# Transformer forward pass with convolution, attention and feed-forward blocks

A Trainium2 kernel in Tile, and a series of changes to it. Each change is traced through the code, then its result is given.

The kernel keeps eight [128, 512] residual tiles `x[k]` in SBUF and sends them through convolution, memory attention, feed-forward and head attention blocks. Each fp32 operand of `mm3` is split into a high and a low part, and `mm3` adds three TensorE products per step into a PSUM bank, with TensorE work kept in program order. `gemm_steps` is a generator, so other phases run part of a product stream between their own steps through `run` and `drain`. `Norm.then` holds evacuations back until `spread` has produced `nrm.b`. Tile pools with fixed slot counts and tracked reads and writes order DMA, TensorE, VectorE, ScalarE and GpSimd.

## The inputs

The reference program's inputs, by name, type and shape:

~~~text
x: float32 [1, 512, 1024]
mem: float32 [1, 256, 1024]
norm_mix_g: float32 [2, 1024]
norm_mem_g: float32 [2, 1024]
norm_memsrc_g: float32 [2, 1024]
norm_ff_g: float32 [2, 1024]
mem_wq: float32 [2, 1024, 1024]
mem_wk: float32 [2, 1024, 1024]
mem_wv: float32 [2, 1024, 1024]
mem_wo: float32 [2, 1024, 1024]
ff_w1: float32 [2, 1024, 4096]
ff_w2: float32 [2, 4096, 1024]
conv_pw1_w: float32 [1, 1024, 2048]
conv_pw1_b: float32 [1, 2048]
conv_dw_w: float32 [1, 31, 1024]
conv_dw_b: float32 [1, 1024]
conv_ln_g: float32 [1, 1024]
conv_ln_b: float32 [1, 1024]
conv_pw2_w: float32 [1, 1024, 1024]
conv_pw2_b: float32 [1, 1024]
kv_norm_g: float32 [1024]
kvf_w: float32 [1024, 2064]
fgate_b: float32 [16]
fox_wq: float32 [1, 1024, 1024]
fox_wo: float32 [1, 1024, 1024]
final_norm_g: float32 [1024]
mix_norm_2: float32 [2, 1024]
ffn_norm_2: float32 [2, 1024]
final_norm_2: float32 [1024]
conv_w_in_2: float32 [1, 1024, 3072]
conv_kernel_2: float32 [1, 3, 1024]
conv_w_out_2: float32 [1, 1024, 1024]
attn_w_qkv_2: float32 [1, 1024, 3072]
attn_w_out_2: float32 [1, 1024, 1024]
rel_bias_2: float32 [32, 16]
ffn_w_gate_2: float32 [2, 1024, 2816]
ffn_w_up_2: float32 [2, 1024, 2816]
ffn_w_down_2: float32 [2, 2816, 1024]
~~~

## The kernel

This version passes the check below. Parts that the changes do not touch are left out, as marked.

~~~python
from contextlib import ExitStack
import math
import numpy as np
import concourse.bass as bass
import concourse.tile as tile
from concourse import mybir
F32 = mybir.dt.float32
F32R = mybir.dt.float32r
BF16 = mybir.dt.bfloat16
AF = mybir.ActivationFunctionType
OP = mybir.AluOpType
AX = mybir.AxisListType
P = 128
T = 512
D = 1024
KT = D // P
NT = T // P
FF1 = 4096
FF2 = 2816
TAPS = 31
BIG = 1.0e30
POOL_TAPS = 11
START_AHEAD = 2
JOBS_BEFORE, JOBS_SUMS, JOBS_SPREAD = 9, 12, 13
NORM_AT = (13, 18)
MEMORY_NORM_AT = (13, 2)
PLAN = ((8, 8), (8, 4), (8, 8), (16, 8), (16, 8), (16, 8), (8, 6), (16, 0))
PLAN_AHEAD = ((8, 8), (8, 8), (8, 8), (8, 8), (16, 8), (16, 8), (8, 6), (16, 0))
AHEAD = 8
BIAS_AHEAD = 3
FRACS = (0.4, 0.35, 0.25)
FIRST_FRACS = (0.55, 0.4, 0.05)
LAST_FRACS = (0.35, 0.4, 0.25)
GAIN_SRC = [
# ... lines 35 to 67 left out
def model_kernel(tc, a, c_mats, c_onehot, c_lnn, out):
    nc = tc.nc
    es = ExitStack()
    def pool(name, bufs=1, stack=None, **kw):
        return (stack or es).enter_context(tc.tile_pool(name=name, bufs=bufs, reuse_waits="tile", **kw))
    def matmul(*args, **kw):
        tc.keep_in_program_order(nc.tensor.matmul(*args, **kw))
    def transpose(*args):
        tc.keep_in_program_order(nc.tensor.transpose(*args))
    def pinned(ins):
        return tc.keep_in_program_order(ins)
    def drain(gen):
        for _ in gen:
            pass
    const = pool("const")
    wraw = pool("wraw")
    wsp = pool("wsp")
    dram = pool("dram", space=bass.MemoryType.DRAM)
    psum = {}
    def banks(g, s, t):
        if psum:
            psum["stack"].close()
        psum["stack"] = ExitStack()
        psum["pool"] = pool("ps", stack=psum["stack"], space=bass.MemoryType.PSUM)
        psum["bufs"] = {"g": g, "s": s, "t": t}
    def bank(tag="g"):
        return psum["pool"].tile([P, 512], F32, name="ps_" + tag, tag=tag, bufs=psum["bufs"][tag])
    banks(4, 2, 2)
    hp_all = pool("h", 16)
    mats = const.tile([P, 2 * P], F32, name="mats")
    nc.scalar.dma_start(mats, c_mats)
    ident = mats[:, 0:P]
    tri = mats[:, P : 2 * P]
    ones = const.tile([P, P], F32, name="ones")
    nc.vector.memset(ones, 1.0)
    mhalf = const.tile([P, 4], F32, name="mhalf")
    nc.vector.memset(mhalf, -0.5)
    x = [const.tile([P, T], F32, name=f"x{k}", tag=f"x{k}") for k in range(KT)]
    rows_total = sum(n for _, n in GAIN_SRC) * KT
    gcols = const.tile([P, rows_total], F32, name="gcols")
    gidx = {}
    def gain(name, i=0):
        c0 = gidx[name] + i * KT
        return gcols[:, c0 : c0 + KT]
    def load_weights(specs, nk=KT):
        raw = wraw.tile([P, KT, 256], F32, name="raw", tag="raw", bufs=3)
# ... lines 114 to 126 left out
    def split_weights(view, shape):
        slot = "ab"[turn[0] // 2 % 2]
        turn[0] += 1
        hi = wsp.tile(shape, F32R, name="whi", tag="whi" + slot, bufs=2)
        lo = wsp.tile(shape, F32R, name="wlo", tag="wlo" + slot, bufs=2)
        nc.scalar.copy(hi, view)
        nc.vector.tensor_tensor(lo, view, hi.bitcast(F32), op=OP.subtract)
        return hi, lo
    def mm3(acc, w, act, start, stop):
        matmul(acc, w[0], act[0], start=start, stop=False)
        matmul(acc, w[0], act[1], start=False, stop=False)
        matmul(acc, w[1], act[0], start=False, stop=stop)
    def prepare(specs, nk):
        raw = load_weights(specs, nk)
        return [split_weights(raw[:, 0:nk, i * P : (i + 1) * P], [P, nk, P]) for i in range(len(specs))]
    def gemm_steps(specs, acts, evac, first=False, norm=None):
        nk = len(acts)
        for c in range(0, len(specs), 2):
            w = prepare(specs[c : c + 2], nk)
            nm = len(w)
            acc = [bank("g") for _ in range(nm)]
            outer = c == 0 and first
            order = [(k, m) for k in range(nk) for m in range(nm)] if outer else [(k, m) for m in range(nm) for k in range(nk)]
            for k, m in order:
                mm3(acc[m], (w[m][0][:, k, :], w[m][1][:, k, :]), acts[k], k == 0, k == nk - 1)
                if k == nk - 1:
                    if norm is None:
                        evac(c + m, acc[m])
                    else:
                        norm.then(lambda i=c + m, b=acc[m]: evac(i, b))
                yield
    def run(gen, n):
        for _ in range(n):
            if next(gen, StopIteration) is StopIteration:
                return
    def gemm(*args, hooks=(), **kw):
        gen = gemm_steps(*args, **kw)
        at = 0
        for step, fn in hooks:
            run(gen, step - at)
            at = step
            fn()
        drain(gen)
    def cols(src, r0=0, c0=0, n=KT):
        return [(src, r0, c0 + m * P) for m in range(n)]
    def split_into(hi, lo, src):
        nc.scalar.copy(hi, src)
        nc.vector.tensor_tensor(lo, src, hi.bitcast(F32), op=OP.subtract)
    def split_act(ap, src, tag="a"):
        hi = ap.tile([P, T], F32R, name="ahi", tag=tag)
        lo = ap.tile([P, T], F32R, name="alo", tag=tag)
        split_into(hi, lo, src)
        return hi, lo
    def gained_act(ap, src, g, tag="a"):
        hi = ap.tile([P, T], F32R, name="ahi", tag=tag)
        lo = ap.tile([P, T], F32R, name="alo", tag=tag)
        nc.scalar.activation(hi, src, AF.Identity, scale=g)
        nc.vector.scalar_tensor_tensor(lo, src, g, hi.bitcast(F32), op0=OP.mult, op1=OP.subtract)
        return hi, lo
    class Stats:
        def __init__(self, pl=const):
            self.ssq = pl.tile([P, T], F32, name="ssq", tag="ssq")
            self.pl = pl
            self.n = 0
            self.ssq2 = None
        def add(self, src, split=False):
            if self.n == 0 or (split and self.n == 1):
                dst = self.ssq if self.n == 0 else self.pl.tile([P, T], F32, name="ssq2", tag="ssq2")
                if self.n == 1:
                    self.ssq2 = dst
            else:
                dst = const.tile([P, T], F32, name="sq", tag="sq", bufs=2)
            nc.scalar.activation(dst, src, AF.Square)
            if split and self.n >= 2 and self.n % 2:
                nc.vector.tensor_tensor(self.ssq2, self.ssq2, dst, op=OP.add)
            elif self.n and dst is not self.ssq2:
                nc.gpsimd.tensor_tensor(self.ssq, self.ssq, dst, op=OP.add)
            self.n += 1
# ... lines 205 to 213 left out
    def rsqrt_mean(sums, eps):
        n = sums.shape[1]
        ms = const.tile([P, n], F32, name="ms", tag=f"ms{n}", bufs=2)
        nc.vector.tensor_scalar(ms, sums, 1.0 / D, eps, op0=OP.mult, op1=OP.add)
        r = const.tile([P, n], F32, name="rtm", tag=f"rtm{n}", bufs=3)
        nc.gpsimd.tensor_tensor(r, ms, mhalf[:, 0:n], op=OP.pow)
        return r
    def across(r):
# ... lines 222 to 226 left out
        rb = const.tile([P, T], F32, name="rb", tag="rb", bufs=2)
        nc.scalar.copy(rb, b)
        return rb
    class Norm:
        def __init__(self, stats, eps=1e-6):
            self.stats, self.eps = stats, eps
            self.b, self.waiting = None, []
        def then(self, fn):
            if self.b is None:
                self.waiting.append(fn)
            else:
                fn()
        def sums(self):
            self.tm = rsqrt_mean(self.stats.column_sums(), self.eps)
        def spread(self):
            self.b = across(self.tm)
            for fn in self.waiting:
                fn()
            self.waiting = []
        def hooks(self, s0=NORM_AT[0], s1=NORM_AT[1]):
            return [(s0, self.sums), (s1, self.spread)]
# ... lines 248 to 251 left out
    grow = sp.tile([P, 5, P], F32, name="grow")
# ... lines 253 to 268 left out
    xtok = [sp.tile([P, D], F32, name="xt", tag="tok", bufs=6) for _ in range(NT)]
# ... lines 270 to 272 left out
    def gain_columns(b):
        c0 = 0 if b == 0 else 2 * KT + (b - 1) * P
        m = 2 * KT if b == 0 else min(P, rows_total - c0)
        tp = bank("t")
        transpose(tp[:, 0:m], grow[0:m, b, :], ident[0:m, 0:m])
        nc.scalar.copy(gcols[:, c0 : c0 + m], tp[:, 0:m])
    gain_columns(0)
    ssq_tok = const.tile([P, NT], F32, name="ssq_tok")
    for t in range(NT):
        junk = sp.tile([P, D], BF16, name="junk", tag="junk", bufs=1)
# ... lines 283 to 286 left out
    def normalised_column(k):
        b = bank("s")
        for t in range(NT):
            transpose(b[:, t * P : (t + 1) * P], xtok[t][:, k * P : (k + 1) * P], ident)
        h[k] = gained_act(hp_all, b, gain("norm_mix_g", 0)[:, k : k + 1])
# ... lines 292 to 294 left out
    def residual_load():
        for t in range(NT):
            xt = sp.tile([P, D], F32, name="xt", tag="tok", bufs=6)
            nc.sync.dma_start(xt, a["x"][0, t * P : (t + 1) * P, :])
            xt2.append(xt)
    def residual_column(k):
        b = bank("t")
        for t in range(NT):
            transpose(b[:, t * P : (t + 1) * P], xt2[t][:, k * P : (k + 1) * P], ident)
        nc.scalar.copy(x[k], b)
    pw1 = a["conv_pw1_w"][0]
    dw = gidx["conv_dw_w"]
    def other_gains():
        for b in range(1, 4):
            gain_columns(b)
    us, cv = [], []
    def early_gains():
        for l in loads[1:6]:
            nc.sync.dma_start(*l)
    def pointwise_pair(c, hooks=()):
        res = {}
        def evac(m, acc):
            if m == 0:
                t = cp.tile([P, T], F32, name="sg", tag="tmp", bufs=3)
                nc.scalar.activation(t, acc, AF.Sigmoid, bias=gain("conv_pw1_b", 1)[:, c : c + 1])
                res[0] = t
            else:
                nc.vector.scalar_tensor_tensor(
                    u[:, TAPS - 1 :], acc, gain("conv_pw1_b", 0)[:, c : c + 1], res[0], op0=OP.add, op1=OP.mult
                )
        u = cp.tile([P, TAPS - 1 + T], F32, name="u", tag="u", bufs=KT)
# ... lines 326 to 328 left out
    def depthwise(c):
        u = us[c]
        def tapw(j):
            return gcols[:, dw + j * KT + c : dw + j * KT + c + 1]
# ... lines 333 to 336 left out
        pa = cp.tile([P, T], F32, name="pa", tag="pa", bufs=2)
        for j in range(TAPS - POOL_TAPS, TAPS):
            if j == TAPS - POOL_TAPS:
                nc.scalar.activation(pa, u[:, j : j + T], AF.Identity, scale=tapw(j))
            else:
                pr = cp.tile([P, T], F32, name="pr", tag="pr", bufs=2)
# ... lines 343 to 347 left out
    mss = const.tile([P, 4], F32, name="mss")
    memT = []
    mtok = []
    def memory_load():
        nc.vector.memset(mss, 1.0)
        for t in range(2):
            mt = sp.tile([P, D], F32, name="mt", tag="tok", bufs=6)
            nc.sync.dma_start(mt, a["mem"][0, t * P : (t + 1) * P, :])
            junk = sp.tile([P, D], BF16, name="junk", tag="junk", bufs=1)
# ... lines 357 to 361 left out
    def memory_columns(k):
# ... lines 363 to 368 left out
        mT = cp.tile([P, 2, 256], F32, name="memT", tag="memT", bufs=4)
        nc.scalar.copy(mT, b)
        memT.append(mT)
    def memory_acts(l):
        res = []
        for k in range(KT):
            g = gain("norm_memsrc_g", l)[:, k : k + 1]
            if k % 2 == 0:
                hi = vp.tile([P, 2, 256], F32R, name="mhi", tag="mhl", bufs=8)
                lo = vp.tile([P, 2, 256], F32R, name="mlo", tag="mhl", bufs=8)
# ... lines 379 to 386 left out
    def memory_gained(l):
        res = []
        for k in range(KT):
            if k % 2 == 0:
                t = vp.tile([P, 2, 256], F32, name="mg", tag="mg", bufs=4)
# ... lines 392 to 396 left out
    def memory_kv(l, head, which, acts):
# ... lines 398 to 420 left out
        st = cp.tile([P, T], F32, name="kvst", tag="kvst", bufs=2)
        nc.scalar.copy(st, b)
        dt = dram.tile([P, T], F32, name=f"kv{l}{head}{which}", tag=f"kv{l}{head}{which}")
# ... lines 424 to 426 left out
    def memory_jobs(lo, hi):
        for i in range(lo, hi):
            l, hd, wh = jobs[i]
            memory_kv(l, hd, wh, macts[l])
    def first_columns():
        early_gains()
        for k in range(START_AHEAD):
            normalised_column(k)
# ... lines 435 to 476 left out
    def evac_pw2(m, acc):
        nc.vector.scalar_tensor_tensor(x[m], acc, gain("conv_pw2_b")[:, m : m + 1], x[m], op0=OP.add, op1=OP.add)
        st.add(x[m])
    gemm(cols(a["conv_pw2_w"][0]), h2, evac_pw2, first=True)
    start.close()
    def residual(st):
        def evac(m, acc):
            nc.vector.tensor_tensor(x[m], acc, x[m], op=OP.add)
            if st is not None:
                st.add(x[m])
        return evac
    def memory_attention(l, st):
        nrm = Norm(st)
        banks(3, 3, 2)
        with ExitStack() as s:
# ... lines 492 to 496 left out
            def head_q(hd):
                qs[hd] = []
                def evac(m, acc):
                    t = mp.tile([P, T], F32, name="t", tag="tmp", bufs=3)
                    nc.vector.scalar_tensor_tensor(t, acc, 1.0 / 16.0, nrm.b, op0=OP.mult, op1=OP.mult)
                    qs[hd].append(split_act(ap, t))
                return gemm_steps(cols(wq, 0, hd * 256, 2), h, evac, first=hd == 0, norm=nrm)
            def load_kv(hd):
                kv = {}
                for wh in "kv":
                    raw = mp.tile([P, 2, 256], F32, name="kvraw", tag="kvraw", bufs=2)
                    nc.sync.dma_start(raw.rearrange("p a b -> p (a b)"), kv_dram[l, hd, wh])
                    hi = mp.tile([P, 2, 256], F32R, name="kvhi", tag="kv", bufs=8)
                    lo = mp.tile([P, 2, 256], F32R, name="kvlo", tag="kv", bufs=8)
# ... lines 511 to 513 left out
            gen = head_q(0)
            run(gen, 1)
            kv = load_kv(0)
            run(gen, MEMORY_NORM_AT[0] - 1)
            nrm.sums()
            drain(gen)
            for hd in range(4):
                if hd:
                    kv = load_kv(hd)
                fill = head_q(hd + 1) if hd < 3 else gemm_steps(cols(wo), o[0:4], residual(None))
                q = qs[hd]
                es_ = []
                if hd == 0:
                    run(fill, MEMORY_NORM_AT[1])
                    nrm.spread()
                    run(fill, 6)
                for half in range(2):
                    sc = bank("s")
                    for i in range(2):
                        t = half * 2 + i
# ... lines 534 to 537 left out
                    nm = mp.tile([P, 2], F32, name="nm", tag="nm", bufs=4)
                    nc.vector.tensor_reduce(
                        nm, sc.rearrange("p (a b) -> p a b", a=2), axis=AX.X, op=OP.max, negate=True
                    )
                    e = mp.tile([P, T], F32, name="e", tag="e", bufs=3)
                    sm = mp.tile([P, 2], F32, name="sm", tag="sm", bufs=4)
                    for i in range(2):
                        nc.scalar.activation(
                            e[:, i * 256 : (i + 1) * 256], sc[:, i * 256 : (i + 1) * 256], AF.Exp,
                            bias=nm[:, i : i + 1], accum_out=sm[:, i : i + 1],
                        )
                    rs = mp.tile([P, 2], F32, name="rs", tag="rs", bufs=4)
                    nc.vector.reciprocal(rs, sm)
                    for i in range(2):
                        ev = e[:, i * 256 : (i + 1) * 256]
                        nc.gpsimd.tensor_scalar(ev, ev, rs[:, i : i + 1], 1.0, op0=OP.mult, op1=OP.mult)
                    es_.append(e)
                run(fill, 8 if hd else 4)
                pts = []
                for j in range(2):
                    pt = bank("t")
                    for t in range(NT):
                        c0 = (t % 2) * 256 + j * P
                        transpose(pt[:, t * P : (t + 1) * P], es_[t // 2][:, c0 : c0 + P], ident)
                    hi = mp.tile([P, T], F32R, name="phi", tag="p", bufs=4)
                    lo = mp.tile([P, T], F32R, name="plo", tag="p", bufs=4)
                    split_into(hi, lo, pt)
                    pts.append((hi, lo))
                run(fill, 8 if hd else 4)
                for m in range(2):
                    po = bank("s")
                    for j in range(2):
                        w = tuple(z[:, j, m * P : (m + 1) * P] for z in kv["v"])
                        mm3(po, w, pts[j], j == 0, j == 1)
                    o.append(split_act(ap, po))
                drain(fill)
            st2 = Stats()
            gemm(cols(wo, 4 * P), o[4:8], residual(st2), first=True)
        return st2
    def ff_sqrelu(l, st, last=None):
        nrm = Norm(st)
        with ExitStack() as s:
            ap = pool("fact", 22, s)
            fp = pool("fftmp", stack=s)
            h = [gained_act(hp_all, x[k], gain("norm_ff_g", l)[:, k : k + 1]) for k in range(KT)]
            st2 = Stats()
            for hc in range(FF1 // D):
                hid = []
                def evac(m, acc, hid=hid):
                    t = fp.tile([P, T], F32, name="t", tag="t", bufs=4)
                    nc.vector.scalar_tensor_tensor(t, acc, 0.0, nrm.b, op0=OP.max, op1=OP.mult)
                    u = fp.tile([P, T], F32, name="u", tag="u", bufs=4)
                    nc.scalar.activation(u, t, AF.Square)
                    hid.append(split_act(ap, u))
                gemm(cols(a["ff_w1"][l], 0, hc * D), h, evac, first=hc == 0, norm=nrm, hooks=nrm.hooks() if hc == 0 else ())
                final = hc == FF1 // D - 1
# ... lines 594 to 597 left out
    def swiglu(l, st, last=None, finish=None):
        nrm = Norm(st)
        banks(4, 2, 2)
        with ExitStack() as s:
            ap = pool("gact", 22, s)
            fp = pool("gtmp", stack=s)
            h = [gained_act(hp_all, x[k], gain("ffn_norm_2", l)[:, k : k + 1]) for k in range(KT)]
            st2 = Stats()
            wg, wu, wd = a["ffn_w_gate_2"][l], a["ffn_w_up_2"][l], a["ffn_w_down_2"][l]
            m0 = 0
            for n in (8, 8, 6):
                hid = []
                for j in range(n):
                    c = (m0 + j) * P
                    res = {}
                    def evac(m, acc, res=res, hid=hid):
                        if m == 0:
                            t = fp.tile([P, T], F32, name="t", tag="t", bufs=4)
                            nc.vector.tensor_tensor(t, acc, nrm.b, op=OP.mult)
                            g = fp.tile([P, T], F32, name="g", tag="g", bufs=4)
                            nc.scalar.activation(g, t, AF.Silu)
                            nc.gpsimd.tensor_tensor(g, g, nrm.b, op=OP.mult)
                            res[0] = g
                        else:
                            u = fp.tile([P, T], F32, name="u", tag="u", bufs=4)
                            nc.vector.tensor_tensor(u, acc, res[0], op=OP.mult)
                            hid.append(split_act(ap, u))
                    first = m0 + j == 0
                    gemm([(wg, 0, c), (wu, 0, c)], h, evac, first=first, norm=nrm, hooks=nrm.hooks() if first else ())
                final = m0 + n == FF2 // P
                n_cols = 6 if final and finish else KT
                gemm(cols(wd, m0 * P, 0, n_cols), hid, (last or residual(st2)) if final else residual(None), first=True)
                if n_cols < KT:
                    finish(cols(wd, m0 * P, n_cols * P, KT - n_cols), hid)
                m0 += n
        return st2
    def heads_attention(specs, fold, h, nrm, bias_of, hp, wo, prologue, ahead=0):
# ... lines 635 to 638 left out
        def tick():
            if pieces:
                pieces.pop(0)[1]()
        def flush(owner):
            while any(key == owner for key, fn in pieces):
                tick()
        def parts_of(owner, view, nk, width, f, cuts, pl, tag):
            w = []
            def gained(v, k0, n):
                ins = nc.gpsimd.tensor_tensor(
                    v, v, f[:, k0 : k0 + n].unsqueeze(2).to_broadcast([P, n, width]), op=OP.mult
                )
                if owner[1] > 0:
                    pinned(ins)
            def high(v, k0, n):
                if not w:
                    w.append(pl.tile([P, nk, width], F32R, name="whi", tag="whi" + tag, bufs=2))
                    w.append(pl.tile([P, nk, width], F32R, name="wlo", tag="wlo" + tag, bufs=2))
                nc.scalar.copy(w[0][:, k0 : k0 + n, :], v)
            def low(v, k0, n):
                nc.vector.tensor_tensor(
                    w[1][:, k0 : k0 + n, :], v, w[0][:, k0 : k0 + n, :].bitcast(F32), op=OP.subtract
                )
            n = nk // cuts
            for k0 in range(0, nk, n):
                v = view[:, k0 : k0 + n, :]
                for fn in (gained, high, low) if f is not None else (high, low):
                    pieces.append((owner, lambda fn=fn, v=v, k0=k0: fn(v, k0, n)))
            return w
        class KeysQueries:
            def __init__(self, pair):
                self.pair, self.at, self.w = pair, 0, {}
                self.raw = load_weights(
                    [(specs[z][0], 0, specs[z][1] + pair * P) for z in "kq"]
                )
                qk[pair] = {}
                self.weights(0)
            def weights(self, m):
                f = None if fold is None else fold["kq"[m]]
                self.w[m] = parts_of(
                    ("kq", self.pair, m), self.raw[:, :, m * P : (m + 1) * P], KT, P, f, 2, wsp, "a"
                )
            def evac(self, m, acc):
                t = hp.tile([P, T], F32, name="t", tag="tmp", bufs=3)
                nc.vector.scalar_tensor_tensor(t, acc, 1.0 if m == 0 else -0.125, nrm.b, op0=OP.mult, op1=OP.mult)
                hi = hp.tile([P, 2, T], F32R, name="qk", tag=("kh", "q")[m], bufs=(1, 2)[m])
                lo = hi if m else hp.tile([P, 2, T], F32R, name="kl", tag="kl", bufs=1)
                for e in range(2):
                    own, other = halves[e], halves[1 - e]
                    nc.scalar.copy(hi[own, e, :], t[own, :])
                    dst = hi[other, e, :] if m else lo[own, e, :]
                    nc.vector.tensor_tensor(dst, t[own, :], hi[own, e, :].bitcast(F32), op=OP.subtract)
                if m == 0:
                    for e in range(2):
                        nc.gpsimd.memset(lo[halves[1 - e], e, :].bitcast(F32), 0.0)
                    for e in range(2):
                        nc.vector.tensor_copy(hi[halves[1 - e], e, :], hi[halves[e], e, :].bitcast(F32))
                qk[self.pair][m] = (hi, lo)
            def products(self):
# ... lines 698 to 703 left out
                for m, k in order:
                    if m not in acc:
                        flush(("kq", self.pair, m))
                        acc[m] = bank("g")
                    mm3(acc[m], (self.w[m][0][:, k, :], self.w[m][1][:, k, :]), h[k], k == 0, k == KT - 1)
                    if k == KT - 1:
# ... lines 710 to 712 left out
        def kq_run(pair, n):
            for _ in range(n):
                kq = kqs[pair][0]
                run(kqs[pair][1], 1)
                kq.at += 1
                if kq.at == (16 if pair == 0 else 8) and pair < 7:
                    nxt = KeysQueries(pair + 1)
                    kqs[pair + 1] = (nxt, nxt.products())
                if kq.at == 16 and pair < 7:
                    kqs[pair + 1][0].weights(1)
                tick()
        def v_steps(grp):
# ... lines 725 to 728 left out
            for j in range(2):
                f = None if fold is None else fold["v"][:, 4 * j : 4 * j + 4]
                w.append(parts_of(("v", grp), raw[:, 4 * j : 4 * j + 4, :], 4, 256, f, 2, wsp, "b"))
            def products():
                flush(("v", grp))
                for tt in range(2):
                    b = bank("g")
                    for t2 in range(2):
                        t = tt * 2 + t2
                        for k in range(KT):
                            wv = tuple(z[:, k % 4, :] for z in w[k // 4])
                            act = tuple(z[:, t * P : (t + 1) * P] for z in h[k])
                            mm3(b[:, t2 * 256 : (t2 + 1) * 256], act, wv, k == 0, k == KT - 1)
                            if t2 == 1 and k == KT - 1:
                                evac(tt, b)
                            if k % 2 == 1:
                                yield
            def evac(tt, b):
                vt = hp.tile([P, 2, 256], F32, name="vt", tag="tmp", bufs=3)
                for i in range(2):
                    nc.scalar.activation(
                        vt[:, i, :], b[:, i * 256 : (i + 1) * 256], AF.Identity,
                        scale=nrm.tm[:, tt * 2 + i : tt * 2 + i + 1],
                    )
                    v = hp.tile([P, 4, P], F32R, name="v", tag="v", bufs=8)
                    src = vt[:, i, :].rearrange("p (h f) -> p h f", h=4)
                    nc.scalar.copy(v[:, :, 0:64], src)
                    nc.vector.tensor_tensor(v[:, :, 64:128], src, v[:, :, 0:64].bitcast(F32), op=OP.subtract)
                    vg[grp].append(v)
            return products()
        class Output:
            def __init__(self, grp):
                self.grp, self.w = grp, {}
                self.raw = wraw.tile([P, 2, D], F32, name="raw", tag="raw", bufs=3)
                nc.sync.dma_start(
                    self.raw, wo[2 * grp * P : 2 * (grp + 1) * P, :].rearrange("(k p) n -> p k n", p=P)
                )
            def weights(self, j):
                if j not in self.w:
                    self.w[j] = parts_of(
                        ("w", self.grp, j), self.raw[:, :, j * 512 : (j + 1) * 512], 2, 512, None, 2, wsp,
                        "a" if self.grp == 3 else "b",
                    )
            def product(self, acc, m, k):
                j, c = m // 4, m % 4 * P
                flush(("w", self.grp, j))
                mm3(acc, tuple(z[:, k, c : c + P] for z in self.w[j]), o[2 * self.grp + k], k == 0, k == 1)
            def steps(self):
                for m in range(KT):
                    acc = bank("g")
                    for k in range(2):
                        self.product(acc, m, k)
                        if k == 1:
                            nc.vector.tensor_tensor(x[m], acc, x[m], op=OP.add)
                        yield
            def last(self, st):
                evac = residual(st)
                for c in range(0, KT, 4):
                    acc = [bank("ggss"[i]) for i in range(4)]
                    for k in range(2):
                        for i in range(4):
# ... lines 790 to 793 left out
        def bias_early(head):
            if head not in biases:
                biases[head] = {}
                bias_fns[head] = bias_of(head)
            i = (3, 2, 0, 1)[len(biases[head])]
            biases[head][i] = bias_fns[head](i)
        def scores(head):
            pair, e = divmod(head, 2)
            sm = hp.tile([P, NT], F32, name="sm", tag="sm", bufs=3)
            mx = hp.tile([P, NT], F32, name="mx", tag="mx", bufs=3)
            rs = hp.tile([P, NT], F32, name="rs", tag="rs", bufs=3)
            sall = hp.tile([P, 10 * P], F32, name="sall", tag="s", bufs=1)
# ... lines 806 to 835 left out
        def transposed(pr):
            pts = []
            for js in ((0,), (1, 3), (2,)):
# ... lines 839 to 846 left out
                hi = hp.tile([P, T], F32R, name="phi", tag="p", bufs=6)
                lo = hp.tile([P, T], F32R, name="plo", tag="p", bufs=6)
# ... lines 849 to 853 left out
        def values(head, pts):
# ... lines 855 to 861 left out
            if e == 0:
                ots[pair] = hp.tile([P, T], F32, name="ot", tag="ot", bufs=1)
            ot = ots[pair]
            lowp = hp.tile([P, T], F32, name="lowp", tag="tmp", bufs=3)
            nc.scalar.copy(lowp[0:64, :], po[64:128, :])
            nc.vector.tensor_tensor(ot[64 * e : 64 * e + 64, :], po[0:64, :], lowp[0:64, :], op=OP.add)
            if e == 1:
                hl = hp.tile([P, 2, T], F32R, name="o", tag="o", bufs=5)
# ... lines 870 to 877 left out
        def begin(key):
            kind, grp = key[0], int(key[1])
            if kind == "v":
                live[key] = v_steps(grp)
                return
            if grp not in outs:
                outs[grp] = Output(grp)
                live[key] = outs[grp].steps()
# ... lines 886 to 905 left out
        for pair in range(8):
# ... lines 907 to 913 left out
            for e in range(2):
                head = pair * 2 + e
                pr = scores(head)
                fr = (FIRST_FRACS if head == 0 else FRACS) if pair < 7 else LAST_FRACS
                for part in range(3):
                    goal = int(round(total * (e + sum(fr[: part + 1])) / 2))
                    for fn in seq[done:goal]:
                        fn()
                    done = goal
                    if part == 0 and pend is not None:
                        values(*pend)
                        pend = None
# ... lines 926 to 934 left out
    def fox(st):
        nrm = Norm(st)
        wkv = a["kvf_w"]
        with ExitStack() as s:
            hp = pool("xatt", stack=s)
            h = [split_act(hp_all, x[k]) for k in range(KT)]
            gk = gain("kv_norm_g")
            fr = hp.tile([P, KT, 16], F32, name="fr", tag="fr")
            nc.gpsimd.dma_start(fr, wkv[:, 2 * D : 2 * D + 16].rearrange("(k p) n -> p k n", p=P))
            fb = hp.tile([P, 16], F32, name="fb", tag="fb")
            nc.gpsimd.dma_start(fb, a["fgate_b"].unsqueeze(0).to_broadcast([P, 16]))
            nc.gpsimd.tensor_tensor(fr, fr, gk.unsqueeze(2).to_broadcast([P, KT, 16]), op=OP.mult)
            fw = hp.tile([P, KT, 64], F32R, name="fw", tag="p", bufs=6)
            nc.vector.memset(fw.bitcast(F32), 0.0)
            nc.scalar.copy(fw[:, :, 0:16], fr)
            nc.vector.tensor_tensor(fw[:, :, 32:48], fr, fw[:, :, 0:16].bitcast(F32), op=OP.subtract)
            W = NT * 16
            g = {}
            def small(name):
                return hp.tile([P, W], F32, name=name, tag=name)
            def gate_products():
                b = bank("s")
                for k in range(KT):
                    matmul(b[0:64, :], fw[:, k, :], h[k][0], start=k == 0, stop=False)
                    matmul(b[0:64, :], fw[:, k, :], h[k][1], start=False, stop=k == KT - 1)
                zl = hp.tile([16, T], F32, name="zl", tag="tmp", bufs=3)
                nc.scalar.copy(zl, b[32:48, :])
                z = hp.tile([16, T], F32, name="z", tag="tmp", bufs=3)
                nc.vector.tensor_tensor(z, b[0:16, :], zl, op=OP.add)
                g["z"] = z
            def gate_columns():
                b = bank("s")
                for t in range(NT):
                    transpose(b[:, t * 16 : (t + 1) * 16], g["z"][:, t * P : (t + 1) * P], ident[0:16, 0:16])
                zt = small("zt")
                for t in range(NT):
                    nc.vector.scalar_tensor_tensor(
                        zt[:, t * 16 : (t + 1) * 16], b[:, t * 16 : (t + 1) * 16], nrm.tm[:, t : t + 1], fb,
                        op0=OP.mult, op1=OP.add,
                    )
                ab, den, y2, poly, lf = (small(n) for n in ("ab", "den", "y2", "poly", "lf"))
                nc.scalar.activation(ab, zt, AF.Abs)
                nc.scalar.activation(ab, ab, AF.Exp, scale=-1.0)
                nc.vector.tensor_scalar(den, ab, 2.0, None, op0=OP.add)
                nc.vector.reciprocal(den, den)
                nc.vector.tensor_tensor(ab, ab, den, op=OP.mult)
                nc.vector.tensor_tensor(y2, ab, ab, op=OP.mult)
                nc.vector.tensor_scalar(poly, y2, 2.0 / 17.0, None, op0=OP.mult)
                for n in (15, 13, 11, 9, 7, 5, 3, 1):
                    nc.vector.scalar_tensor_tensor(poly, poly, 2.0 / n, y2 if n > 1 else ab, op0=OP.add, op1=OP.mult)
                nc.vector.scalar_tensor_tensor(lf, zt, 0.0, poly, op0=OP.min, op1=OP.subtract)
                g["lf"] = lf
            def running_sums():
                lf = g["lf"]
                b = bank("s")
                for t in range(NT):
                    for t2 in range(t + 1):
# ... lines 992 to 999 left out
            def sums_to_rows():
# ... lines 1001 to 1003 left out
                cfm = hp.tile([16, T], F32, name="cfm", tag="tmp", bufs=3)
                nc.vector.tensor_copy(cfm, b[0:16, :])
                g["cd"] = dram.tile([16, T], F32, name="cd", tag="cd")
                nc.sync.dma_start(g["cd"], cfm)
            def prologue(kq, v):
                kq(10)
                gate_products()
# ... lines 1011 to 1020 left out
            def bias_of(head):
                cb = hp.tile([P, T], F32, name="cb", tag="cb", bufs=2)
                nc.sync.dma_start(cb, g["cd"][head : head + 1, :].to_broadcast([P, T]))
                def bias(i):
                    n = (i + 1) * P
                    dt = hp.tile([P, T], F32, name="dt", tag="dt", bufs=3)
# ... lines 1027 to 1039 left out
    def dilated_bias(gp):
        oh = gp.tile([32, 640], F32, name="oh")
        nc.gpsimd.dma_start(oh, c_onehot)
        ln = gp.tile([16, 640], F32, name="ln")
        nc.gpsimd.dma_start(ln, c_lnn)
        rbias = gp.tile([32, 16], F32, name="rbias")
        nc.gpsimd.dma_start(rbias, a["rel_bias_2"])
        gt = gp.tile([16, 640], F32, name="gt")
        gd = dram.tile([16, P, 640], F32, name="gd", tag="gd")
        def rows():
            for c0, n in ((0, 512), (512, 128)):
                b = bank("t")
                matmul(b[0:16, 0:n], rbias, oh[:, c0 : c0 + n], start=True, stop=True)
                nc.vector.tensor_tensor(gt[:, c0 : c0 + n], b[0:16, 0:n], ln[:, c0 : c0 + n], op=OP.add)
        def send(i):
            pinned(nc.sync.dma_start(gd[:, 8 * i : 8 * i + 8, :], gt.unsqueeze(1).to_broadcast([16, 8, 640])))
        return gd, rows, send
    def dilated(st, gd):
        nrm = Norm(st)
        w = a["attn_w_qkv_2"][0]
        with ExitStack() as s:
            hp = pool("datt", stack=s)
            h = [gained_act(hp_all, x[k], gain("mix_norm_2", 1)[:, k : k + 1]) for k in range(KT)]
            def prologue(kq, v):
                kq(11)
                nrm.sums()
                kq(3)
                nrm.spread()
                kq(2)
                v(16)
            def bias_of(head):
                tb = hp.tile([P, T], F32, name="tb", tag="tb", bufs=3)
                row = gd[head, 0:1, 127:639]
                skew = bass.AP(tensor=row.tensor, offset=row.offset, ap=[[639, P], [1, T]])
                nc.sync.dma_start(tb, skew)
                return lambda i: tb[:, 384 - P * i : 512]
# ... lines 1076 to 1084 left out
    def last1(m, acc):
        nc.vector.tensor_tensor(x[m], acc, x[m], op=OP.add)
        st_a.add(x[m])
        nc.vector.tensor_scalar(x[m], x[m], gain("final_norm_g")[:, m : m + 1], None, op0=OP.mult)
        st_b.add(x[m])
# ... lines 1090 to 1092 left out
    def sums_12():
        r1 = rsqrt_mean(st_a.column_sums(), 1e-6)
        ms = const.tile([P, NT], F32, name="ms", tag="ms4", bufs=2)
# ... lines 1096 to 1099 left out
        r["r12"] = const.tile([P, NT], F32, name="r12")
        nc.vector.tensor_tensor(r["r12"], r1, r2, op=OP.mult)
    def spread_12():
        norm_12.tm = r["r12"]
        norm_12.spread()
    with ExitStack() as s:
# ... lines 1106 to 1114 left out
        def pair_cu(c, hooks=()):
            res = {}
            def evac(m, acc):
                t = cp.tile([P, T], F32, name="t", tag="tmp", bufs=6)
                nc.vector.tensor_tensor(t, acc, norm_12.b, op=OP.mult)
                res[m] = t
                if m == 1:
                    short_conv(c, res)
            gemm([(w, 0, D + c * P), (w, 0, 2 * D + c * P)], h, evac, first=c == 0, norm=norm_12, hooks=hooks)
        def short_conv(c, res):
            z = cp.tile([P, T + 2], F32, name="z", tag="z", bufs=3)
            nc.gpsimd.memset(z[:, 0:2], 0.0)
            nc.gpsimd.tensor_tensor(z[:, 2:], res[0], res[1], op=OP.mult)
            y = cp.tile([P, T], F32, name="y", tag="y", bufs=4)
            def tapw(j):
                return gcols[:, ck + j * KT + c : ck + j * KT + c + 1]
# ... lines 1131 to 1134 left out
        def evac_b(m, acc):
            t = cp.tile([P, T], F32, name="tb", tag="tmp", bufs=6)
            nc.vector.tensor_tensor(t, acc, norm_12.b, op=OP.mult)
            bres[m] = t
        def scaled_x():
            rb1 = across(r["r1"])
            for k in range(KT):
                nc.gpsimd.tensor_tensor(x[k], x[k], rb1, op=OP.mult)
# ... lines 1143 to 1158 left out
    def last2(m, acc):
        nc.vector.tensor_tensor(x[m], acc, x[m], op=OP.add)
        st_f.add(x[m])
        nc.scalar.activation(x[m], x[m], AF.Identity, scale=gain("final_norm_2")[:, m : m + 1])
    def finish(specs, acts):
        n = len(acts)
        w = prepare(specs, n)
        acc = [bank("g") for _ in range(2)]
        sq = [const.tile([P, T], F32, name="sq", tag="sq", bufs=2) for _ in range(2)]
        rf = {}
        def products(half, i):
            tok = slice(half * 256, half * 256 + 256)
            m = KT - 2 + i
            for k in range(n):
                mm3(acc[i][:, tok], (w[i][0][:, k, :], w[i][1][:, k, :]), tuple(z[:, tok] for z in acts[k]), k == 0, k == n - 1)
            nc.vector.tensor_tensor(x[m][:, tok], acc[i][:, tok], x[m][:, tok], op=OP.add)
            nc.scalar.activation(sq[i][:, tok], x[m][:, tok], AF.Square)
            nc.scalar.activation(x[m][:, tok], x[m][:, tok], AF.Identity, scale=gain("final_norm_2")[:, m : m + 1])
        def scale(half):
            b = bank("t")
            for t in range(2 * half, 2 * half + 2):
                for i, q in enumerate([st_f.ssq] + sq):
                    matmul(b[:, t : t + 1], q[:, t * P : (t + 1) * P], ones[:, 0:1], start=i == 0, stop=i == 2)
            rf[half] = rsqrt_mean(b[:, 2 * half : 2 * half + 2], 1e-6)
        def tokens(half):
            for t in range(2 * half, 2 * half + 2):
                for j in range(2):
                    b = bank("gs"[j])
                    for k in range(4):
                        transpose(b[:, k * P : (k + 1) * P], x[4 * j + k][:, t * P : (t + 1) * P], ident)
                    y = hp_all.tile([P, T], F32, name="y", tag="a")
                    r = rf[half][:, t % 2 : t % 2 + 1]
                    if j == 0:
                        nc.scalar.activation(y, b, AF.Identity, scale=r)
                    else:
                        nc.vector.tensor_scalar(y, b, r, None, op0=OP.mult)
                    nc.sync.dma_start(out[0, t * P : (t + 1) * P, j * 512 : (j + 1) * 512], y)
# ... lines 1196 to 1198 left out
        scale(0)
        products(1, 1)
        tokens(0)
        scale(1)
        tokens(1)
    swiglu(1, st, last2, finish)
    psum["stack"].close()
    es.close()
_INS = [
    "x", "mem", "norm_mix_g", "norm_mem_g", "norm_memsrc_g", "norm_ff_g", "mem_wq", "mem_wk", "mem_wv", "mem_wo",
    "ff_w1", "ff_w2", "conv_pw1_w", "conv_pw1_b", "conv_dw_w", "conv_dw_b", "conv_ln_g", "conv_ln_b", "conv_pw2_w",
    "conv_pw2_b", "kv_norm_g", "kvf_w", "fgate_b", "fox_wq", "fox_wo", "final_norm_g", "mix_norm_2", "ffn_norm_2",
    "final_norm_2", "conv_w_in_2", "conv_kernel_2", "conv_w_out_2", "attn_w_qkv_2", "attn_w_out_2", "rel_bias_2",
    "ffn_w_gate_2", "ffn_w_up_2", "ffn_w_down_2",
]
_CONSTS = ["c_mats", "c_onehot", "c_lnn"]
def kernel(**inputs):
    import concourse.bacc as bacc
    from concourse.bass_utils import run_bass_kernel_spmd
    nc = bacc.Bacc("TRN2", target_bir_lowering=False, num_devices=1)
    arrays, args = {}, {}
    data = [(n, np.ascontiguousarray(inputs[n])) for n in _INS] + list(zip(_CONSTS, shape_constants()))
    for name, arr in data:
        arrays[f"in_{name}"] = np.ascontiguousarray(arr)
        args[name] = nc.dram_tensor(
            f"in_{name}", arr.shape, mybir.dt.from_np(arr.dtype), kind="ExternalInput"
        ).ap()
    out = nc.dram_tensor("out_0", (1, T, D), F32, kind="ExternalOutput").ap()
# ... lines 1227 to 1231 left out
~~~

## The check

Each version is built for the chip and then run in the instruction-level simulator with its race detector on. The run must end, and the outputs must be finite and agree with the reference within bounds. A version can fail by a data race (a PSUM bank conflict among them), a semaphore race, a deadlock, NaN or inf, wrong values, a read of memory that it has not written, or a refusal by the build. The simulator fills memory that was never written with NaN and refuses most reads of bytes that still belong to an earlier tile. Tile gives a tile its slot at its first write; tiles of one tag take their slots in the order in which the code first writes them, while other ready work may be reordered; a deadlock over slots is found when the kernel is built.

## Change 1, to the kernel above

This one passes the check and is taken as given; some later changes start from it.

~~~diff
--- before.py
+++ after.py
@@ -83,15 +83,21 @@
     wraw = pool("wraw")
     wsp = pool("wsp")
     dram = pool("dram", space=bass.MemoryType.DRAM)
-    psum = {}
+    psum = ExitStack()
+    ps_pool = pool("ps", stack=psum, space=bass.MemoryType.PSUM)
+    by_use = list(range(8))
+    rings, held = {}, set()
     def banks(g, s, t):
-        if psum:
-            psum["stack"].close()
-        psum["stack"] = ExitStack()
-        psum["pool"] = pool("ps", stack=psum["stack"], space=bass.MemoryType.PSUM)
-        psum["bufs"] = {"g": g, "s": s, "t": t}
+        free = list(by_use)
+        for tag, n in (("g", g), ("s", s), ("t", t)):
+            rings[tag], free = free[:n], free[n:]
     def bank(tag="g"):
-        return psum["pool"].tile([P, 512], F32, name="ps_" + tag, tag=tag, bufs=psum["bufs"][tag])
+        i = next(i for i in rings[tag] if i not in held)
+        rings[tag].remove(i)
+        rings[tag].append(i)
+        by_use.remove(i)
+        by_use.append(i)
+        return ps_pool.tile([P, 512], F32, name="ps_" + tag, tag=f"bank{i}", bufs=1)
     banks(4, 2, 2)
     hp_all = pool("h", 16)
     mats = const.tile([P, 2 * P], F32, name="mats")
@@ -144,10 +150,12 @@
         for c in range(0, len(specs), 2):
             w = prepare(specs[c : c + 2], nk)
             nm = len(w)
-            acc = [bank("g") for _ in range(nm)]
+            acc = {}
             outer = c == 0 and first
             order = [(k, m) for k in range(nk) for m in range(nm)] if outer else [(k, m) for m in range(nm) for k in range(nk)]
             for k, m in order:
+                if m not in acc:
+                    acc[m] = bank("g")
                 mm3(acc[m], (w[m][0][:, k, :], w[m][1][:, k, :]), acts[k], k == 0, k == nk - 1)
                 if k == nk - 1:
                     if norm is None:
@@ -645,9 +653,11 @@
         def parts_of(owner, view, nk, width, f, cuts, pl, tag):
             w = []
             def gained(v, k0, n):
-                ins = nc.gpsimd.tensor_tensor(
-                    v, v, f[:, k0 : k0 + n].unsqueeze(2).to_broadcast([P, n, width]), op=OP.mult
-                )
+                by = f[:, k0 : k0 + n].unsqueeze(2).to_broadcast([P, n, width])
+                if False:
+                    nc.vector.tensor_tensor(v, v, by, op=OP.mult)
+                    return
+                ins = nc.gpsimd.tensor_tensor(v, v, by, op=OP.mult)
                 if owner[1] > 0:
                     pinned(ins)
             def high(v, k0, n):
@@ -733,6 +743,8 @@
                 flush(("v", grp))
                 for tt in range(2):
                     b = bank("g")
+                    own = by_use[-1]
+                    held.add(own)
                     for t2 in range(2):
                         t = tt * 2 + t2
                         for k in range(KT):
@@ -741,6 +753,7 @@
                             mm3(b[:, t2 * 256 : (t2 + 1) * 256], act, wv, k == 0, k == KT - 1)
                             if t2 == 1 and k == KT - 1:
                                 evac(tt, b)
+                                held.discard(own)
                             if k % 2 == 1:
                                 yield
             def evac(tt, b):
@@ -943,7 +956,7 @@
             nc.gpsimd.dma_start(fr, wkv[:, 2 * D : 2 * D + 16].rearrange("(k p) n -> p k n", p=P))
             fb = hp.tile([P, 16], F32, name="fb", tag="fb")
             nc.gpsimd.dma_start(fb, a["fgate_b"].unsqueeze(0).to_broadcast([P, 16]))
-            nc.gpsimd.tensor_tensor(fr, fr, gk.unsqueeze(2).to_broadcast([P, KT, 16]), op=OP.mult)
+            nc.vector.tensor_tensor(fr, fr, gk.unsqueeze(2).to_broadcast([P, KT, 16]), op=OP.mult)
             fw = hp.tile([P, KT, 64], F32R, name="fw", tag="p", bufs=6)
             nc.vector.memset(fw.bitcast(F32), 0.0)
             nc.scalar.copy(fw[:, :, 0:16], fr)
@@ -1202,7 +1215,7 @@
         scale(1)
         tokens(1)
     swiglu(1, st, last2, finish)
-    psum["stack"].close()
+    psum.close()
     es.close()
 _INS = [
     "x", "mem", "norm_mix_g", "norm_mem_g", "norm_memsrc_g", "norm_ff_g", "mem_wq", "mem_wk", "mem_wv", "mem_wo",
~~~

## Change 2, on top of change 1

~~~diff
--- before.py
+++ after.py
@@ -150,7 +150,7 @@
         for c in range(0, len(specs), 2):
             w = prepare(specs[c : c + 2], nk)
             nm = len(w)
-            acc = {}
+            acc = [bank("g") for _ in range(nm)]
             outer = c == 0 and first
             order = [(k, m) for k in range(nk) for m in range(nm)] if outer else [(k, m) for m in range(nm) for k in range(nk)]
             for k, m in order:
@@ -654,7 +654,7 @@
             w = []
             def gained(v, k0, n):
                 by = f[:, k0 : k0 + n].unsqueeze(2).to_broadcast([P, n, width])
-                if False:
+                if owner[:2] == ("kq", 1):
                     nc.vector.tensor_tensor(v, v, by, op=OP.mult)
                     return
                 ins = nc.gpsimd.tensor_tensor(v, v, by, op=OP.mult)
~~~

The change makes `acc` in `gemm_steps` a list of banks requested before the loop, and moves the `gained` multiply for the `kq` weights of pair 1 to VectorE, unpinned. Two things are to be checked: whether `acc[m]` names one and the same bank from `k == 0` to `k == nk - 1`, and whether `high` and `low` read `v` only after that multiply.

`acc` is now a list of tiles, but `if m not in acc:` still guards `acc[m] = bank("g")`. The integer `m` never equals a tile, so every step takes a fresh bank, and k = 0 to 7 of one `m` land in different tiles. In `memory_attention`, `banks(3, 3, 2)` gives ring g three banks. Call those of the last two steps of `head_q(0)` X and Y; `nrm.b` is None, so `norm.then` defers both evacuations. `run(fill, MEMORY_NORM_AT[1])` starts `head_q(1)`: the list takes the third bank and X, and step one takes Y.

Y has `bufs=1`, so that step's first matmul waits for the deferred `evac`. This reads `nrm.b`, made by the later `nrm.spread()`, where `across` moves `tm` from token partitions to token columns. Its last copy reads `b`, a name this kernel gives to banks that TensorE fills, and TensorE's program order puts that work behind the waiting matmul. The circle is closed.

`pieces` emits the pair 1 multiply before `high` and `low` on the same `v`, which orders them. The scattered sums would also be wrong, but slots are settled during the build.

Verdict: it deadlocks.

Result: the version deadlocked.

~~~text
DeadlockException: Deadlock detected!
Tile kvraw_3297 (needed by I-3298, InstDMACopy from kernel.py::516) is waiting for a slot of tag 'kvraw' (without tag= or offset=, a tile's tag is its name) of pool 'matt' (bufs=2); all of that tag's slots are held by kvraw_3111, kvraw_3117.
Tile kvhi_3113 (needed by I-3115, InstTensorCopy from kernel.py::181) is waiting for a slot of tag 'kv' of pool 'matt' (bufs=8); all of that tag's slots are held by kvhi_2653, kvhi_2659, kvhi_2927, kvhi_2933, kvlo_2654, kvlo_2660, kvlo_2928, kvlo_2934.
Tile whi_3171 (needed by I-3173, InstTensorCopy from kernel.py::138) is waiting for a slot of tag 'whib' of pool 'wsp' (bufs=2); all of that tag's slots are held by whi_2734, whi_2738.
[cut]
~~~

## Change 3, on top of change 1

~~~diff
--- before.py
+++ after.py
@@ -654,7 +654,7 @@
             w = []
             def gained(v, k0, n):
                 by = f[:, k0 : k0 + n].unsqueeze(2).to_broadcast([P, n, width])
-                if False:
+                if owner[:2] == ("kq", 1):
                     nc.vector.tensor_tensor(v, v, by, op=OP.mult)
                     return
                 ins = nc.gpsimd.tensor_tensor(v, v, by, op=OP.mult)
~~~

The change moves the in-place `gained` multiply for the `kq` weights of pair 1 from GpSimd to VectorE, where it is not pinned. Two things are to be checked: whether the load of `raw` for pair 1 can finish without VectorE work queued behind the multiply, and whether `high` and `low` read `v` only after the multiply has written it.

`owner[:2] == ("kq", 1)` sends four multiplies to VectorE where `fold` is given: two `m`, each in two cuts of four k. `kq_run` makes `KeysQueries(1)` when `kq.at` is 16 for pair 0, after `flush(("kq", 0, m))` has emitted all of pair 0's pieces. For its slot the load of `raw` (`bufs=3`) waits for the accesses of an older `raw`, and their code runs ahead of pair 1's pieces, which `pieces.pop(0)` takes in order. The multiply writes `v` in place, takes no new slot, and skips `pinned`, so ready VectorE work may pass it. The load needs nothing behind it.

`parts_of` appends `gained`, `high`, `low` for each `k0` with the same bound `v`, and they are popped in that order. The ScalarE copy and the VectorE subtract thus get a tracked wait on the write. The two `whia` slots that `high` needs come from pair 0, whose 16 steps are already issued.

Both inputs start at partition 0, so in the same quadrant, as the Trainium skill's page "VectorE: DVE Perf Modes" asks. It gives `tensor_tensor` no two-port mode, so each element is read before it is overwritten.

Verdict: it passes the check.

Result: the version passed the check.

## Change 4, to the kernel above

~~~diff
--- before.py
+++ after.py
@@ -552,7 +552,7 @@
                         ev = e[:, i * 256 : (i + 1) * 256]
                         nc.gpsimd.tensor_scalar(ev, ev, rs[:, i : i + 1], 1.0, op0=OP.mult, op1=OP.mult)
                     es_.append(e)
-                run(fill, 8 if hd else 4)
+                run(fill, 8 if hd else 6)
                 pts = []
                 for j in range(2):
                     pt = bank("t")
@@ -563,7 +563,7 @@
                     lo = mp.tile([P, T], F32R, name="plo", tag="p", bufs=4)
                     split_into(hi, lo, pt)
                     pts.append((hi, lo))
-                run(fill, 8 if hd else 4)
+                run(fill, 8 if hd else 5)
                 for m in range(2):
                     po = bank("s")
                     for j in range(2):
~~~

The change raises the `fill` steps that `memory_attention` runs for head 0 from 4 to 6 before the `pt` transposes and from 4 to 5 after them. Two things are to be checked: whether `run` and the later `drain(fill)` leave every product and `evac` issued exactly once, and whether the `ap` tiles of `qs[1]` and `o` are first written in an order their slots allow.

`head_q(1)` has two columns over eight `h` tiles, so `fill` holds 16 steps: m = 0 with k 0 to 7, then m = 1. For head 0 the calls run 2 steps and, after `nrm.spread()`, 6 more, which ends m = 0 and issues its `evac`. The next 6 are k 0 to 5 of m = 1. Of the 5 after `pts` only two exist, k 6 and 7, the last with `evac`. The third `next` returns `StopIteration`, `run` returns, and `drain(fill)` finds nothing. Every product and both evacuations are issued once.

Steps 13 and 14, six matmuls, now precede the eight `pt` transposes. They add into `acc[1]`, first written at step 9, from weights split at step 1, and read nothing of `pts`, so TensorE's program order stays free of a circle.

`split_act` writes `ap` tiles for `qs[1]` at steps 8 and 16. Step 16 falls after `pts` and before the first `po`, where 8 + 4 + 4 put it too. The first writes of the tag keep one sequence, `qs[1]` then `o`, and each tile succeeds the same earlier tile.

Verdict: it passes the check.

Result: the version passed the check.
